# A change to a kernel

A Trainium2 kernel in raw Bass. Each change is traced through the code before it is run; then its result is given, and at the end why.

## The inputs

From the reference program:

~~~python
D_MODEL = 1024
BATCH = 1
SEQ = 256
DEPTH = 2
N_MEM = 256
D_MIX = D_MODEL
NSA_HEADS = 8
NSA_KV_HEADS = 2
NSA_GROUP = NSA_HEADS // NSA_KV_HEADS
HEAD_DIM = 64
D_NSA = NSA_HEADS * HEAD_DIM
D_KV = NSA_KV_HEADS * HEAD_DIM
ROT_DIM = HEAD_DIM // 4
ROPE_THETA = 500000.0
CMP_BLOCK = 32
CMP_STRIDE = 16
CMP_HIDDEN = 256
SEL_BLOCK = 64
SEL_TOPN = 16
WINDOW = 512
Q_BLOCK = 128
D_CONV = D_MIX // 4
CONV_WIDTH = 31
D_POOL = D_MIX // 4
POOL_WINDOWS = (2, 4, 8, 16)
POOL_GROUP = D_POOL // len(POOL_WINDOWS)
IN_SPLITS = (D_NSA,) + (D_KV,) * 6 + (3 * NSA_HEADS, D_CONV, D_CONV, D_POOL)
IN_OFFSETS = tuple(int(v) for v in np.cumsum(IN_SPLITS)[:-1])
D_IN = sum(IN_SPLITS)
XA_HEADS = 4
XA_HEAD_DIM = D_MODEL // XA_HEADS
PEER_HEADS = 8
PEER_KEYS = 128
PEER_EXPERTS = PEER_KEYS ** 2
PEER_QDIM = 256
PEER_HALF = PEER_QDIM // 2
PEER_TOPK = 16
TOKEN_CHUNK = 128
EPS = 1e-6
NEG = -1e30
FORCE = 1e4
kernel_name = 'hymba_style_nsa_conv_pool_peer_block'
~~~

The reference program's inputs, by name, type and shape:

~~~text
x: float32 [1, 256, 1024]
mem: float32 [1, 256, 1024]
positions: int32 [1, 256]
norm_mix_g: float32 [2, 1024]
w_in: float32 [2, 1024, 2072]
cmp_pe: float32 [2, 2, 32, 64]
cmp_w1: float32 [2, 2, 2048, 256]
cmp_w2: float32 [2, 2, 256, 64]
conv_w: float32 [2, 31, 256]
conv_b: float32 [2, 256]
conv_ln_g: float32 [2, 256]
conv_ln_b: float32 [2, 256]
conv_pw_w: float32 [2, 256, 256]
conv_pw_b: float32 [2, 256]
pool_w: float32 [2, 4, 64, 64]
pool_scale: float32 [2, 256]
w_out: float32 [2, 1024, 1024]
norm_xa_g: float32 [2, 1024]
norm_mem_g: float32 [2, 1024]
xa_wq: float32 [2, 1024, 1024]
xa_wkv: float32 [2, 1024, 2048]
xa_wo: float32 [2, 1024, 1024]
norm_ffn_g: float32 [2, 1024]
peer_wq: float32 [2, 1024, 2048]
peer_subkeys: float32 [2, 2, 128, 128]
peer_u: float32 [2, 16384, 1024]
peer_v: float32 [2, 16384, 1024]
final_g: float32 [1024]
~~~

## The kernel

This version passes the check below. Parts that the changes do not touch are left out, as marked.

~~~python
from contextlib import ExitStack
import math
import numpy as np
import concourse.bass as bass
from concourse import mybir
F32 = mybir.dt.float32
I32 = mybir.dt.int32
U32 = mybir.dt.uint32
ALU = mybir.AluOpType
ACT = mybir.ActivationFunctionType
AX = mybir.AxisListType
P = 128
D = 1024
KC = D // P
TILES = 2
S = TILES * P
DEPTH = 2
STAGES = DEPTH * TILES
N_MEM = 256
HEADS, KV_HEADS, HD = 8, 2, 64
CMP_BLOCK, CMP_STRIDE, CMP_HIDDEN = 32, 16, 256
N_CMP = (S - CMP_BLOCK) // CMP_STRIDE + 1
NC = 16
CONV_W = 31
HIST = CONV_W - 1
POOL_WINDOWS = (2, 4, 8, 16)
XH = 4
PH, PK, TOPK = 8, 128, 16
# ... lines 29 to 34 left out
HALF = ROT // 2
# ... lines 36 to 38 left out
BPE = 5
BDV = B - BPE
BLK = 512
# ... lines 42 to 58 left out
BLOCKS = ["ab", "zq", "zk1", "zk2", "ck", "cv", "wo0", "wo1", "xq0", "xq1", "xo0", "xo1", "pq0", "pq1", "pq2", "pq3"]
MEM_BLOCKS = ["mk0", "mk1", "mv0", "mv1"]
WHERE = {n: i for i, n in enumerate(BLOCKS + MEM_BLOCKS)}
STEP_JOBS = {
    "mem_norm": ["MT0", "MT1", "MT2", "MT3"], "mix_norm": ["NT0", "NT1"], "ab": ["AB"], "zq": ["ZQ"], "zk1": ["ZK1"],
# ... lines 64 to 72 stand in the diff
    "mem_kv4": ["MV0"], "mem_kv5": ["MV1"], "mem_kv6": ["MV2"], "mem_kv7": ["MV3"],
    "ffn_norm": ["NF0", "NF1"], "pq0": ["PQ0"], "pq1": ["PQ1"], "pq2": ["PQ2"], "pq3": ["PQ3"],
    "sub_scores0": ["PK0"], "sub_scores1": ["PK1"], "sub_scores2": ["PK2"], "sub_scores3": ["PK3"],
}
JOB_BLOCKS = {"AB": ["ab"], "ZQ": ["zq"], "ZK1": ["zk1"], "ZK2": ["zk2"], "HID": ["ck", "cv"], "WO0": ["wo0"],
              "WO1": ["wo1"], "XQ0": ["xq0"], "XQ1": ["xq1"], "XW0": ["xo0"], "XW1": ["xo1"], "PQ0": ["pq0"],
              "PQ1": ["pq1"], "PQ2": ["pq2"], "PQ3": ["pq3"], "MK0": ["mk0"], "MK2": ["mk1"], "MV0": ["mv0"],
# ... lines 80 to 108 stand in the diff
LAST_PLAN = ["rank1", "rank_pairs1", "gates1", "look_up1", "rank2", "rank_pairs2", "gates2", "look_up2", "rank3",
             "rank_pairs3", "gates3", "look_up3"]
def turns(vector, tensor):
    return {"vector": vector, "scalar": vector, "tensor": tensor}
TURNS = turns({"rank_pairs1": 1, "mix_norm": 1, "conv_in": 1, "cmp_hidden": 1, "conv2": 1, "cmp_scores": 1,
# ... lines 114 to 130 left out
ROUNDER = 1.5 * 2 ** 23
SIGNALS = [
# ... lines 133 to 139 stand in the diff
    "k_turned", "v_kept", "pool_kept", "cmp_hidden", "cmp_exp", "cmp_turned", "sel_exp", "sel_turned", "win_exp",
    "win_turned", "pool_mean", "conv_std", "conv_exp", "cat_ready", "xq_ready", "xs_exp", "xs_turned", "xo_ready",
# ... lines 142 to 146 left out
def build_program(nc, a):
    with ExitStack() as ctx:
        def sb(name, shape, dt=F32):
            return ctx.enter_context(nc.sbuf_tensor(name, shape, dt))
        def psum(name, shape):
            return ctx.enter_context(nc.psum_tensor(name, shape, F32))
# ... lines 153 to 159 left out
        h_t = sb("h_t", [P, KC, P])
        area1 = sb("area1", [P, 2048])
        area2 = sb("area2", [P, 2048])
        area3 = sb("area3", [P, 2048])
        kv_t = sb("kv_t", [P, 4, S + NC])
        kv_n = sb("kv_n", [P, TILES * 256])
# ... lines 166 to 169 left out
        cmp_vb = sb("cmp_vb", [P, HEADS, HD])
        p_cmp = sb("p_cmp", [P, HEADS, NC])
        pt_cmp = sb("pt_cmp", [P, P])
# ... lines 173 to 190 left out
        gates = sb("gates", [P, 24])
        st = sb("st", [P, 96])
# ... lines 193 to 200 left out
        half_v = sb("half_v", [P, 16, TOPK])
        top_v = sb("top_v", [P, PH, TOPK])
# ... lines 203 to 208 stand in the diff
        x_probs = area1[:, 0:XH * N_MEM].rearrange("p (h k) -> p h k", h=XH)
        half_s = area1[:, :].rearrange("p (j n) -> p j n", j=16)
        cmp_in = area2[:, 0:1024].rearrange("p (k c n) -> p k c n", k=2, c=16)
        probs_t = area2[:, :].rearrange("p (h c t) -> p h c t", h=HEADS, c=2)
        xprobs_t = area2[:, 0:1024].rearrange("p (h c t) -> p h c t", h=XH, c=2)
        mem_g_area = area2[:, :].rearrange("p (c m) -> p c m", c=KC)
        pq_t = area2[:, :].rearrange("p (j t) -> p j t", j=16)
        z = area3[:, 0:ZW]
# ... lines 217 to 223 stand in the diff
        xo_t = cat_t
        u_landed = [ctx.enter_context(nc.semaphore(f"u_landed{j}")) for j in range(B)]
        v_landed = [ctx.enter_context(nc.semaphore(f"v_landed{j}")) for j in range(B)]
        sems = {n: ctx.enter_context(nc.semaphore(n)) for n in SIGNALS}
        w_landed = [ctx.enter_context(nc.semaphore(f"w_landed{j}")) for j in range(RING)]
        filled = [ctx.enter_context(nc.semaphore(f"bank_filled{j}")) for j in range(BANKS)]
        drained = [ctx.enter_context(nc.semaphore(f"bank_drained{j}")) for j in range(BANKS)]
# ... lines 231 to 235 left out
        def tile_const(name, lo=0, n=None):
            at, w = TC[name]
            return tcon[:, at + lo:at + (w if n is None else lo + n)]
        def stage(dense, experts, mem_layer=None, first=False, last=False):
# ... lines 240 to 256 left out
            def bank_of(job):
                return bank[at[job] % BANKS]
            def wait_filled(eng, job):
                eng.wait_ge(filled[at[job] % BANKS], at[job] // BANKS + 1)
            def wait_drained(eng, job):
                eng.wait_ge(drained[at[job] % BANKS], at[job] // BANKS + 1)
            def drain(ins, job):
                ins.then_inc(drained[at[job] % BANKS], 1)
# ... lines 265 to 301 left out
            with nc.Block(no_gpsimd_drain=not last) as block:
# ... lines 303 to 386 left out
                def _(dve):
# ... lines 388 to 501 left out
                    def conv_taps(lo, hi):
# ... lines 503 to 514 left out
                        if hi == CONV_W:
                            dve.sem_inc(sems["conv_out"], 1)
                    def rope():
                        dve.wait_ge(sems["z_copied"], 3)
                        turn = [z[:, 0:1280].rearrange("p (h d) -> p h d", h=20)[:, :, i * HALF:(i + 1) * HALF]
# ... lines 520 to 526 left out
                        v.tensor_tensor(turn[1], rope_tmp[2], rope_tmp[3], ALU.add).then_inc(sems["kv_rope_done"], 1)
# ... lines 528 to 532 left out
                    def cmp_inputs():
                        dve.wait_ge(sems["k_turned"], 1)
                        at_pe, _ = SMALL["pe"]
                        for kind in range(2):
                            for kvh in range(KV_HEADS):
                                rows = slice(kvh * HD, (kvh + 1) * HD)
                                for half in range(2):
                                    out = cmp_in[half * HD:(half + 1) * HD, kind, :, kvh * NC:(kvh + 1) * NC]
                                    for hi in range(2):
# ... lines 542 to 544 left out
                                        v.tensor_tensor(
                                            out[:, hi * 8:hi * 8 + 8, :], tok,
                                            smalls[rows, pe_at:pe_at + 8].unsqueeze(2).to_broadcast([HD, 8, NC]),
                                            ALU.add).then_inc(sems["cmp_in_built"], 1)
                    def cmp_kv():
# ... lines 550 to 556 stand in the diff
                                [P, KV_HEADS, 4, HD]), ALU.mult)
                        drain(ins, "KC")
                    def score_pairs(prefix, signal):
                        for i in range(4):
# ... lines 561 to 563 left out
                            ins = v.scalar_tensor_tensor(
                                out=probs[:, h0:h0 + 2, :], in0=bank_of(job)[:, :].rearrange("p (h k) -> p h k", h=2),
                                scalar=HD ** -0.5, in1=tile_const("causal").unsqueeze(1).to_broadcast([P, 2, S]),
                                op0=ALU.mult, op1=ALU.add)
                            drain(ins, job)
# ... lines 569 to 582 stand in the diff
                            wait_filled(dve, job)
                            ins = v.scalar_tensor_tensor(
                                out=p_cmp[:, 4 * i:4 * i + 4, :],
                                in0=bank_of(job)[:, 0:4 * NC].rearrange("p (h n) -> p h n", h=4),
                                scalar=HD ** -0.5, in1=tile_const("cadd").unsqueeze(1).to_broadcast([P, 4, NC]),
                                op0=ALU.mult, op1=ALU.add)
                            drain(ins, job)
                            wait_drained(dve, job)
                        step(v.tensor_reduce(st[:, 16:24], p_cmp[:, :, :], AX.X, ALU.max, negate=True))
                        v.tensor_tensor(p_cmp[:, :, :], p_cmp[:, :, :],
                                        st[:, 16:24].unsqueeze(2).to_broadcast([P, HEADS, NC]), ALU.add).then_inc(
                                            sems["cmp_max_taken"], 1)
# ... lines 595 to 620 stand in the diff
                        step(v.bn_stats(st[:, 64:70], ct))
                        step(v.bn_aggr(st[:, 70:72], st[:, 64:70]))
                        v.tensor_scalar(st[:, 72:73], st[:, 71:72], EPS, None, ALU.add).then_inc(sems["conv_var"], 1)
                        dve.wait_ge(sems["conv_std"], 1)
                        step(v.reciprocal(st[:, 74:75], st[:, 73:74]))
                        ins = v.tensor_scalar(conv_u[:, :, :].rearrange("p g t -> p (g t)"), ct, st[:, 70:71],
                                              st[:, 74:75], ALU.subtract, ALU.mult)
                        drain(ins, "CT")
                    def conv_act():
                        wait_filled(dve, "CB")
                        for g in range(2):
                            ins = v.tensor_scalar(conv[:, g, :], bank_of("CB")[:, g * P:(g + 1) * P],
# ... lines 633 to 635 left out
                            else:
                                drain(ins, "CB")
                        step.settle()
                        wait_drained(dve, "CB")
                        dve.sem_inc(sems["conv_affine"], 1)
                    def conv_silu():
# ... lines 642 to 644 left out
                        v.tensor_tensor(conv_u[:, :, :], conv[:, :, :], conv_e[:, :, :], ALU.mult).then_inc(
                            sems["conv_silu"], 1)
                    def add_to_x(job, i, signal):
                        cols = xs[:, bass.ds(tile * D + i * BLK, BLK)]
                        wait_filled(dve, job)
                        drain(v.tensor_tensor(cols, cols, bank_of(job)[:, :], ALU.add), job)
                        wait_drained(dve, job)
                        dve.sem_inc(sems[signal], 1)
                    def xa_norm():
# ... lines 654 to 716 left out
                    def look_up(q):
# ... lines 718 to 732 left out
                        v.tensor_tensor(idx[:, 32 * q:32 * q + 32].rearrange("p (h k) -> p h k", h=2), e_hi,
                                        pos_f, ALU.add).then_inc(sems["routed" if q else "first_routed"], 1)
# ... lines 735 to 741 left out
                    steps = {
                        "start": start, "rope_tables": rope_tables, "mem_norm": mem_norm, "mem_gain": mem_gain,
                        "mix_norm": mix_norm, "conv_in": conv_in, "conv0": lambda: conv_taps(taps[0], taps[1]),
                        "conv1": lambda: conv_taps(taps[1], taps[2]), "conv2": lambda: conv_taps(taps[2], taps[3]),
# ... lines 746 to 753 stand in the diff
                        "xo0": lambda: add_to_x("XW0", 0, "x_attended"),
                        "xo1": lambda: add_to_x("XW1", 1, "x_attended"),
# ... lines 756 to 765 left out
                    if last:
                        dve.wait_ge(sems["ffn_gain_loaded"], 16)
                        for t in range(TILES):
                            rows = xs[:, t * D:(t + 1) * D]
                            dve.wait_ge(sems["norm_squares"], t + 1)
                            v.tensor_scalar(st[:, 1:2], st[:, 0:1], 1.0 / D, EPS, ALU.mult, ALU.add).then_inc(
# ... lines 772 to 774 left out
                            v.scalar_tensor_tensor(out=rows, in0=rows, scalar=st[:, 3:4], in1=h_ffn[:, :],
                                                   op0=ALU.mult, op1=ALU.mult).then_inc(sems["out_ready"], 1)
                            dve.wait_ge(sems["out_ready"], t + 1)
                @block.scalar
                def _(act):
                    s = nc.scalar
                    step = Steps(act, sems["scalar_step"])
                    def expert_batch(b, half):
# ... lines 783 to 785 left out
                        for j in range(BPE):
                            act.wait_ge(sems["v_free_pe"], b * BPE + j + 1)
                            s.activation(diag[:, half * BPE + j, :], ident[:, :], ACT.Copy,
                                         scale=wgt_b[:, j:j + 1]).then_inc(sems["diag_done"], 1)
# ... lines 790 to 805 left out
                    def copy_bank(out, job, signal=None, func=ACT.Copy, cols=None, view=None, **kw):
                        wait_filled(act, job)
                        src = bank_of(job)[:, 0:cols] if cols else bank_of(job)[:, :]
                        if view:
                            src = view(src)
                        drain(s.activation(out, src, func, **kw), job)
                        if signal:
                            wait_drained(act, job)
                            act.sem_inc(sems[signal], 1)
                    def c_t(n):
                        return lambda ap: ap.rearrange("p (c t) -> p c t", c=n)
# ... lines 817 to 838 left out
                    def conv_in():
                        wait_filled(act, "AB")
                        s.activation(conv_e[:, :, :], bank_of("AB")[:, 256:512].rearrange("p (g t) -> p g t", g=2),
                                     ACT.Exp, scale=-1.0).then_inc(sems["b_exp"], 1)
# ... lines 843 to 846 left out
                    def turn_kv():
# ... lines 848 to 850 left out
                        s.activation(kv_n[:, bass.ds(tile * 256, 256)].rearrange("p (k d) -> p k d", k=2),
                                     z[:, ZC["vs"]:ZC["vs"] + 512].rearrange("p (k d) -> p k d", k=2)[:, :, 0:P],
                                     ACT.Copy).then_inc(sems["v_kept"], 1)
                        copy_bank(pool_m[:, :, :], "PM", "pool_mean", cols=256, view=c_t(2))
                        s.activation(pool_prev[:, :], z[:, ZC["pool"]:ZC["pool"] + 256], ACT.Copy).then_inc(
                            sems["pool_kept"], 1)
                    def cmp_hidden():
                        wait_filled(act, "HID")
                        drain(s.activation(hid_rows[0:32, :], bank_of("HID")[0:32, :], ACT.Gelu_apprx_tanh), "HID")
                    def cmp_hidden_turn():
                        wait_filled(act, "HT")
                        hid = bank_of("HT")
                        s.activation(hid_k[:, :, :], hid[:, 0:64].rearrange("p (c n) -> p c n", c=2),
                                     ACT.Copy).then_inc(sems["cmp_hidden"], 1)
                        ins = s.activation(hid_v,
                                           hid[:, 64:128].rearrange("p (c n) -> p c n", c=4).unsqueeze(2).to_broadcast(
                                               [P, 4, HEADS, NC]), ACT.Copy)
                        drain(ins, "HT")
                    def exp_heads(scored, done, col):
                        for i in range(4):
                            act.wait_ge(sems[scored], i + 1)
                            for k in range(2):
# ... lines 873 to 878 stand in the diff
                    def turn_probs(prefix, signal):
                        for i in range(4):
# ... lines 881 to 888 stand in the diff
                    def conv_act():
                        act.wait_ge(sems["conv_affine"], 1)
                        s.activation(conv_e[:, :, :], conv[:, :, :], ACT.Exp, scale=-1.0).then_inc(sems["conv_exp"], 1)
                    def small_branches():
                        for job, lo, func, arg, by in (("PY", 6, ACT.Copy, "scale", "psc"),
                                                       ("PW", 4, ACT.Identity, "bias", "pwb")):
                            wait_filled(act, job)
                            for i in range(2):
                                ins = s.activation(cat_t[:, lo + i, :], bank_of(job)[:, i * P:(i + 1) * P], func,
                                                   **{arg: small(by, i, 1)})
                                if i == 0:
                                    step.mark(ins)
                                else:
                                    drain(ins, job)
                        step.settle()
                        for job in ("PY", "PW"):
                            wait_drained(act, job)
                    def xa_scores():
                        for i in range(2):
                            act.wait_ge(sems["xs_max"], i + 1)
                            job = f"XS{i}"
                            for k in range(2):
                                h = 2 * i + k
                                ins = s.activation(x_probs[:, h, :], bank_of(job)[:, k * N_MEM:(k + 1) * N_MEM],
                                                   ACT.Exp, bias=st[:, 16 + h:17 + h], scale=(D // XH) ** -0.5,
                                                   accum_out=st[:, 20 + h:21 + h])
                                if k == 0:
                                    ins.then_inc(sems["xs_exp"], 1)
                                else:
                                    drain(ins, job)
                                    wait_drained(act, job)
                                    act.sem_inc(sems["xs_exp"], 1)
                    def xa_turn():
# ... lines 922 to 924 left out
                    def xa_out():
                        for i in range(2):
                            copy_bank(xo_t[:, 4 * i:4 * i + 4, :], f"XO{i}", "xo_ready", view=c_t(4))
                    def xa_norm():
# ... lines 929 to 941 left out
                    def gate_exps(q):
                        act.wait_ge(sems["experts_ranked"], ranked(q))
                        cols = gate[:, 32 * q:32 * q + 32]
                        s.activation(cols, cols, ACT.Exp).then_inc(sems["gate_exps"], 1)
                    def start():
                        if last:
                            s.activation(junk, xs[:, 0:D], ACT.Square, accum_out=st[:, 0:1]).then_inc(
                                sems["norm_squares"], 1)
                    steps = {
# ... lines 951 to 953 left out
                        "branch_gates": lambda: copy_bank(gates[:, :], "GT", "gate_exp", func=ACT.Exp, cols=24,
                                                          scale=-1.0),
                        "turn_kv": turn_kv, "cmp_hidden": cmp_hidden,
                        "cmp_hidden_turn": cmp_hidden_turn,
                        "sel_scores": lambda: exp_heads("sel_scored", "sel_exp", 40), "cmp_scores": cmp_scores,
                        "cmp_probs": lambda: copy_bank(pt_cmp[:, :], "TCM", "cmp_turned", cols=P),
# ... lines 960 to 966 stand in the diff
                    for i in range(2):
                        steps[f"xq{i}"] = lambda i=i: copy_bank(xq_t[:, 4 * i:4 * i + 4, :], f"XQ{i}", "xq_ready",
                                                                view=c_t(4))
# ... lines 970 to 976 left out
                    if last:
                        for t in range(TILES):
                            if t == 1:
                                act.wait_ge(sems["experts_added"], 1)
                                act.wait_ge(sems["out_ready"], 1)
                                s.activation(junk, xs[:, D:2 * D], ACT.Square, accum_out=st[:, 0:1]).then_inc(
# ... lines 983 to 986 left out
                def _(pe):
                    def expert_batch(b, half):
                        for j in range(BPE):
                            pe.wait_ge(v_landed[j], landed(b))
                            pe.wait_ge(sems["diag_done"], b * BPE + j + 1)
                            for c in range(2):
                                mm = pe.matmul(acc_pe[:, c * 512:(c + 1) * 512], diag[:, half * BPE + j, :],
                                               v_rows[:, j, c * 512:(c + 1) * 512], start=False, stop=False,
                                               skip_group_check=True)
                            mm.then_inc(sems["v_free_pe"], 1)
                    def open_job(job):
                        if at[job] >= BANKS:
                            pe.wait_ge(drained[at[job] % BANKS], at[job] // BANKS)
                        return bank_of(job)
                    def close_job(mm, job):
                        mm.then_inc(filled[at[job] % BANKS], 1)
# ... lines 1003 to 1005 left out
                    def turn(job, sources):
                        out = open_job(job)
                        for i, src in enumerate(sources):
                            mm = pe.transpose(out[:, i * P:(i + 1) * P], src, ident[:, :])
                        close_job(mm, job)
                    def product(out, pairs):
                        for i, (lhs, rhs) in enumerate(pairs):
                            mm = pe.matmul(out, lhs, rhs, start=(i == 0), stop=(i == len(pairs) - 1))
                        return mm
# ... lines 1015 to 1085 left out
                    def cmp_hidden_turn():
                        wait_drained(pe, "HID")
                        out = open_job("HT")
                        for i in range(4):
                            mm = pe.transpose(out[:, i * 32:(i + 1) * 32], hid_rows[0:32, i * P:(i + 1) * P],
                                              ident[0:32, 0:32])
                        close_job(mm, "HT")
                    def cmp_kv():
# ... lines 1094 to 1100 left out
                        for kvh in range(KV_HEADS):
                            mm = product(out[:, NC + kvh * HD:NC + (kvh + 1) * HD],
# ... lines 1103 to 1107 left out
                    def scores(prefix, kind):
                        pe.wait_ge(sems["q_turned"], 1)
                        pe.wait_ge(sems["k_turned"], 1)
                        for i in range(4):
                            out = open_job(f"{prefix}{i}")
                            for k in range(2):
                                h = (i % 2) * 4 + 2 * (i // 2) + k
                                mm = product(out[:, k * S:(k + 1) * S],
                                             [(q_t[head_rows(h), h % 4, :], kv_t[head_rows(h), kind, 0:S])])
                            close_job(mm, f"{prefix}{i}")
                    def cmp_scores():
                        wait_drained(pe, "KC")
                        for i in range(2):
                            out = open_job(f"SC{i}")
                            for k in range(4):
                                h = 4 * i + k
                                mm = product(out[:, k * NC:(k + 1) * NC],
# ... lines 1125 to 1152 stand in the diff
                    def conv_act():
                        wait_drained(pe, "CT")
                        turn("CB", [conv_u[:, g, :] for g in range(2)])
                    def small_branches():
# ... lines 1157 to 1159 left out
                        for i in range(2):
                            mm = product(out[:, i * P:(i + 1) * P], [(pbd[:, i, :], pool_m[:, i, :])])
                        close_job(mm, "PY")
                        pe.wait_ge(sems["conv_silu"], 1)
                        out = open_job("PW")
                        pw = small("pw").rearrange("p (c n) -> p c n", c=2)
                        for o in range(2):
# ... lines 1167 to 1175 stand in the diff
                    def xa_scores():
                        pe.wait_ge(sems["xq_ready"], 2)
                        if first:
                            pe.wait_ge(sems["mem_k_ready"], 4)
                        for i in range(2):
                            out = open_job(f"XS{i}")
                            for k in range(2):
                                h = 2 * i + k
                                mm = product(out[:, k * N_MEM:(k + 1) * N_MEM],
                                             [(xq_t[:, 2 * h + c, :], mem_k[:, 2 * h + c, :]) for c in range(2)])
                            close_job(mm, f"XS{i}")
                    def xa_turn():
# ... lines 1188 to 1191 left out
                    def xa_out():
# ... lines 1193 to 1195 left out
                        for i in range(2):
                            out = open_job(f"XO{i}")
                            for k in range(4):
                                o = 4 * i + k
                                mm = product(out[:, k * P:(k + 1) * P],
# ... lines 1201 to 1203 left out
                    def xo(i):
                        pe.wait_ge(sems["xo_ready"], 2)
                        rows_product(f"XW{i}", need_weights(f"xo{i}"), xo_t)
                    def sub_scores(i):
# ... lines 1208 to 1210 left out
                        for k in range(4):
                            j = 4 * i + k
                            mm = product(out[:, k * P:(k + 1) * P], [(pq_t[:, j, :], subk[:, j % 2, :])])
                        close_job(mm, f"PK{i}")
                    def start():
                        if experts is not None:
                            for _ in range(2 * BPE):
                                pe.sem_inc(sems["v_free_pe"], 1)
# ... lines 1219 to 1221 left out
                    steps = {
# ... lines 1223 to 1226 left out
                        "zk1": lambda: rows_product("ZK1", need_weights("zk1"), h_t),
                        "zk2": lambda: rows_product("ZK2", need_weights("zk2"), h_t),
# ... lines 1229 to 1239 stand in the diff
                    for i in range(2):
                        steps[f"wo{i}"] = lambda i=i: wo(i)
                        steps[f"xq{i}"] = lambda i=i: cols_product(f"XQ{i}", need_weights(f"xq{i}"))
                        steps[f"xo{i}"] = lambda i=i: xo(i)
# ... lines 1244 to 1271 left out
        put(tile, "cvalid", ok)
# ... lines 1273 to 1285 left out
def kernel(**inputs):
    import concourse.bacc as _bacc
    from concourse.bass_utils import run_bass_kernel_spmd as _run
    given = {n: np.asarray(v) for n, v in inputs.items()}
# ... lines 1290 to 1292 left out
    for l in range(DEPTH):
        def put_block(name, w):
            blocks[l * len(WHERE) + WHERE[name]] = columns(w).reshape(P, -1)
        def put(name, value):
            at, w = SMALL[name]
# ... lines 1298 to 1309 stand in the diff
                put_block(f"{name}{i}", w[:, i * BLK:(i + 1) * BLK])
        put("w2", given["cmp_w2"][l].reshape(2, 2, P, HD).transpose(2, 0, 1, 3))
        pe = given["cmp_pe"][l].reshape(2, 16, 2, HD).transpose(3, 0, 2, 1)
        put("pe", np.concatenate([pe, pe], 0))
# ... lines 1314 to 1325 left out
    fixed = np.concatenate([
        head_mask, np.tile(np.arange(TOPK, dtype=np.float32), (P, 1)), np.tile(freqs, (P, 1)),
        given["norm_mem_g"].reshape(DEPTH, KC, P).transpose(2, 0, 1).reshape(P, DEPTH * KC)], 1)
    arrays = {
# ... lines 1330 to 1334 left out
        "ffn_gain": np.tile(given["norm_ffn_g"][:, None, :], (1, P, 1)),
        "final_gain": np.tile(given["final_g"][None, :], (P, 1)),
# ... lines 1337 to 1349 left out
~~~

## The check

Each version is built for the chip and then run in the instruction-level simulator with its race detector on. The run must end, and the outputs must be finite and agree with the reference within bounds. A version can fail by a data race, a semaphore race, a deadlock, NaN or inf, wrong values, a read of memory that it has not written, or a refusal by the build. The simulator fills memory that was never written with NaN and refuses most reads of bytes that still belong to an earlier tile.

## Change 1, to the kernel above

~~~diff
--- before.py
+++ after.py
@@ -64,9 +64,9 @@
     "zk2": ["ZK2"], "branch_gates": ["GT"], "turn_kv": ["KT", "QT", "PM"], "cmp_hidden": ["HID"],
     "cmp_hidden_turn": ["HT"], "cmp_kv": ["KC"],
     "sel_scores": ["SS0", "SS1", "SS2", "SS3"], "cmp_scores": ["SC0", "SC1"], "cmp_probs": ["TCM"],
-    "sel_turn": ["TS0", "TS1", "TS2", "TS3"], "cmp_out": ["OC"], "sel_out": ["OS"],
-    "win_scores": ["SW0", "SW1", "SW2", "SW3"], "win_turn": ["TW0", "TW1", "TW2", "TW3"], "win_out": ["OW"],
-    "conv_norm": ["CT"], "conv_act": ["CB"], "small_branches": ["PY", "PW"], "mix_turn": ["OT"], "wo0": ["WO0"],
+    "sel_turn": ["TS0", "TS1", "TS2", "TS3"],
+    "win_scores": ["SW0", "SW1", "SW2", "SW3"], "win_turn": ["TW0", "TW1", "TW2", "TW3"],
+    "conv_norm": ["CT"], "conv_act": ["CB"], "small_branches": ["PY", "PW"], "wo0": ["WO0"],
     "wo1": ["WO1"], "xa_norm": ["NX0", "NX1"], "xq0": ["XQ0"], "xq1": ["XQ1"], "xa_scores": ["XS0", "XS1"],
     "xa_turn": ["XT0", "XT1"], "xa_out": ["XO0", "XO1"], "xo0": ["XW0"], "xo1": ["XW1"],
     "mem_kv0": ["MK0"], "mem_kv1": ["MK1"], "mem_kv2": ["MK2"], "mem_kv3": ["MK3"],
@@ -80,29 +80,28 @@
               "MV2": ["mv1"]}
 LAST_USE = {b: job for job, names in JOB_BLOCKS.items() for b in names}
 LAST_USE.update({"mk0": "MK1", "mk1": "MK3", "mv0": "MV1", "mv1": "MV3"})
-BANKS = 4
+BANKS = 3
 PLAN = ["rank1", "rank_pairs1", "look_up1", "gates1", "rank2", "mix_norm", "zq", "ab", "rank_pairs2", "gates2",
         "conv_in", "look_up2", "zk1", "zk2", "conv0", "rope", "branch_gates", "rank3", "turn_kv", "conv1",
         "rank_pairs3", "look_up3", "gates3", "cmp_in", "cmp_hidden", "cmp_hidden_turn", "conv2", "cmp_kv",
-        "cmp_scores", "sel_scores", "cmp_probs", "conv3", "cmp_out", "sel_turn", "win_scores", "sel_out",
-        "conv_norm", "win_turn", "conv_act", "conv_silu", "win_out", "small_branches", "mix_turn", "wo0", "wo1",
+        "cmp_scores", "sel_scores", "cmp_probs", "conv3", "cmp_out", "sel_weights", "sel_turn", "win_scores", "sel_out",
+        "conv_norm", "win_weights", "win_turn", "conv_act", "conv_silu", "win_out", "small_branches", "wo0", "wo1",
         "xa_norm", "xq0", "xq1", "xa_scores", "xa_turn", "xa_out", "xo0", "xo1", "ffn_norm", "pq0", "sub_scores0",
         "rank0", "pq1", "pq2", "sub_scores1", "rank_pairs0", "pq3", "sub_scores2", "look_up0", "gates0",
         "sub_scores3"]
 MEM_PLAN = ["rank1", "mix_norm", "ab", "rank_pairs1", "gates1", "look_up1", "rank2", "conv_in", "rank_pairs2",
             "conv0", "conv1", "zq", "look_up2", "gates2", "zk1", "conv2", "zk2", "rope", "rank3", "turn_kv",
             "rank_pairs3", "cmp_in", "branch_gates", "gates3", "look_up3", "cmp_hidden", "cmp_hidden_turn",
-            "cmp_kv", "conv3", "cmp_scores", "sel_scores", "sel_turn", "cmp_probs", "conv_norm", "conv_act",
-            "cmp_out", "conv_silu", "sel_out", "win_scores", "small_branches", "win_turn", "win_out", "mix_turn",
-            "wo0", "wo1", "xa_norm", "xq0", "xq1", "xa_scores", "xa_turn", "xa_out", "mem_gain", "xo0", "mem_kv0",
+            "cmp_kv", "conv3", "cmp_scores", "sel_scores", "sel_weights", "sel_turn", "cmp_probs", "conv_norm", "conv_act",
+            "cmp_out", "conv_silu", "sel_out", "win_scores", "small_branches", "win_weights", "win_turn", "win_out", "wo0", "wo1", "xa_norm", "xq0", "xq1", "xa_scores", "xa_turn", "xa_out", "mem_gain", "xo0", "mem_kv0",
             "mem_kv1", "mem_kv2", "mem_kv3", "mem_kv4", "mem_kv5", "xo1", "mem_kv6", "mem_kv7", "ffn_norm", "pq0",
             "sub_scores0", "rank0", "pq1", "pq2", "sub_scores1", "sub_scores2", "rank_pairs0", "gates0", "look_up0",
             "pq3", "sub_scores3"]
 FIRST_PLAN = ["mix_norm", "rope_tables", "ab", "conv_in", "zq", "mem_norm", "conv0", "zk1", "conv1", "mem_gain",
               "zk2", "rope", "turn_kv", "cmp_in", "branch_gates", "cmp_hidden", "cmp_hidden_turn", "cmp_kv",
-              "sel_scores", "conv2", "mem_kv0", "sel_turn", "mem_kv1", "conv3", "cmp_scores", "conv_norm",
+              "sel_scores", "conv2", "mem_kv0", "sel_weights", "sel_turn", "mem_kv1", "conv3", "cmp_scores", "conv_norm",
               "mem_kv2", "cmp_probs", "mem_kv3", "win_scores", "mem_kv4", "cmp_out", "conv_act", "sel_out",
-              "win_turn", "mem_kv5", "conv_silu", "win_out", "small_branches", "mix_turn", "wo0", "wo1",
+              "win_weights", "win_turn", "mem_kv5", "conv_silu", "win_out", "small_branches", "wo0", "wo1",
               "keep_warm_xa", "xa_norm", "xq0", "xq1", "xa_scores", "mem_kv6", "xa_turn", "mem_kv7", "xa_out", "xo0",
               "xo1", "keep_warm_ffn", "ffn_norm", "pq0", "sub_scores0", "rank0", "rank_pairs0", "look_up0", "pq1",
               "gates0", "pq2", "sub_scores1", "pq3", "sub_scores2", "sub_scores3"]
@@ -133,7 +132,7 @@
     "tile_consts_loaded", "smalls_loaded", "fixed_loaded", "ident_loaded", "mem_loaded", "ffn_gain_loaded",
     "x_loaded", "x_later_loaded", "out_stored",
     "vector_step", "kv_rope_done", "cmp_in_built", "h_scaled", "cmp_max_taken", "cmp_probs_ready",
-    "sel_scored", "win_scored", "o_mixed", "conv_out", "conv_var", "conv_affine", "conv_silu",
+    "sel_scored", "win_scored", "sel_gated", "win_gated", "sel_weighed", "win_weighed", "sel_summed", "o_mixed", "conv_out", "conv_var", "conv_affine", "conv_silu",
     "x_mixed", "x_attended", "norm_var", "norm_rstd", "xs_max", "xs_probs", "experts_ranked", "mem_gained",
     "rope_reduced", "zeroed", "routed",
     "scalar_step", "norm_squares", "norm_std", "x_normed", "z_copied", "gate_exp", "b_exp", "q_turned",
@@ -203,6 +202,7 @@
         top_p = sb("top_p", [P, PH, TOPK], U32)
         h_ps = psum("h_ps", [P, D])
         acc_pe = psum("acc_pe", [P, D])
+        o_ps = psum("o_ps", [P, BLK])
         bank = [psum(f"bank{i}", [P, BLK]) for i in range(BANKS)]
         x_n = area2[:, 0:D]
         probs = area1[:, :].rearrange("p (h k) -> p h k", h=HEADS)
@@ -217,7 +217,6 @@
         xq_t = area3[:, 0:D].rearrange("p (c t) -> p c t", c=KC)
         hid_rows = area2[:, 1536:2048]
         hid_v = area2[:, 1024:1536].rearrange("p (c h n) -> p c h n", c=4, h=HEADS)
-        o_sum, o_one = area3[:, 1024:1536], area3[:, 1536:2048]
         junk = h_t[:, :, :].rearrange("p c t -> p (c t)")
         cat_t = h_t
         rope_tmp = [area2[:, 1024 + 160 * i:1184 + 160 * i].rearrange("p (h d) -> p h d", h=20) for i in range(4)]
@@ -550,7 +549,7 @@
                         wait_filled(dve, "KC")
                         step.mark(v.tensor_copy(cmp_kt[:, :], bank_of("KC")[:, 0:NC]))
                         ins = v.tensor_tensor(
-                            cmp_vb[:, :, :].rearrange("p (k g) d -> p k g d", k=KV_HEADS),
+                            cmp_vb[:, :, :].rearrange("p (g k) d -> p k g d", k=KV_HEADS),
                             bank_of("KC")[:, NC:NC + P].rearrange("p (k d) -> p k d", k=KV_HEADS).unsqueeze(2)
                             .to_broadcast([P, KV_HEADS, 4, HD]),
                             head_mask.rearrange("p (k g) -> p k g", k=KV_HEADS).unsqueeze(3).to_broadcast(
@@ -569,14 +568,16 @@
                             wait_drained(dve, job)
                             v.tensor_reduce(st[:, 8 + h0:8 + h0 + 2], probs[:, h0:h0 + 2, :], AX.X, ALU.max,
                                             negate=True).then_inc(sems[signal], 1)
-                    def gated(branch, sums):
-                        co = st[:, 32:40]
+                    def gated(branch, sums, signal):
+                        co = st[:, 80 + 8 * (branch % 2):88 + 8 * (branch % 2)]
                         step(v.reciprocal(co, sums))
-                        step(v.tensor_tensor(co, co, gates[:, :].rearrange("p (h b) -> p h b", b=3)[:, :, branch],
-                                             ALU.mult))
-                        return co.unsqueeze(2).to_broadcast([P, HEADS, HD])
-                    def heads_of(t):
-                        return t.rearrange("p (h d) -> p h d", h=HEADS)
+                        ins = v.tensor_tensor(co, co, gates[:, :].rearrange("p (h b) -> p h b", b=3)[:, :, branch],
+                                              ALU.mult)
+                        if signal:
+                            ins.then_inc(sems[signal], 1)
+                        else:
+                            step(ins)
+                        return co
                     def cmp_scores():
                         for i in range(2):
                             job = f"SC{i}"
@@ -595,26 +596,22 @@
                     def cmp_probs():
                         dve.wait_ge(sems["cmp_exp"], 1)
                         step(v.tensor_reduce(st[:, 24:32], p_cmp[:, :, :], AX.X, ALU.add))
+                        step(v.tensor_tensor(p_cmp[:, :, :], p_cmp[:, :, :],
+                                             tile_const("cvalid").unsqueeze(1).to_broadcast([P, HEADS, NC]),
+                                             ALU.mult))
+                        co = gated(0, st[:, 24:32], None)
                         v.tensor_tensor(p_cmp[:, :, :], p_cmp[:, :, :],
-                                        tile_const("cvalid").unsqueeze(1).to_broadcast([P, HEADS, NC]),
+                                        co.unsqueeze(2).to_broadcast([P, HEADS, NC]),
                                         ALU.mult).then_inc(sems["cmp_probs_ready"], 1)
-                    def branch_out(job, branch, sums, out):
-                        co = gated(branch, sums)
-                        wait_filled(dve, job)
-                        ins = v.tensor_tensor(heads_of(out), heads_of(bank_of(job)[:, :]), co, ALU.mult)
-                        drain(ins, job)
-                        wait_drained(dve, job)
-                    def sel_out():
+                    def sel_weights():
                         dve.wait_ge(sems["sel_exp"], HEADS)
-                        branch_out("OS", 1, st[:, 40:48], o_one)
-                        step(v.tensor_tensor(o_sum, o_sum, o_one, ALU.add))
+                        gated(1, st[:, 40:48], "sel_gated")
                     def win_scores():
                         wait_filled(dve, "TS3")
                         score_pairs("SW", "win_scored")
-                    def win_out():
+                    def win_weights():
                         dve.wait_ge(sems["win_exp"], HEADS)
-                        branch_out("OW", 2, st[:, 48:56], o_one)
-                        v.tensor_tensor(o_sum, o_sum, o_one, ALU.add).then_inc(sems["o_mixed"], 1)
+                        gated(2, st[:, 48:56], "win_gated")
                     def conv_norm():
                         wait_filled(dve, "CT")
                         ct = bank_of("CT")[:, 0:256]
@@ -746,8 +743,8 @@
                         "conv3": lambda: conv_taps(taps[3], taps[4]), "rope": rope, "branch_gates": branch_gates,
                         "cmp_in": cmp_inputs, "cmp_kv": cmp_kv,
                         "sel_scores": lambda: score_pairs("SS", "sel_scored"), "cmp_scores": cmp_scores,
-                        "cmp_probs": cmp_probs, "cmp_out": lambda: branch_out("OC", 0, st[:, 24:32], o_sum),
-                        "sel_out": sel_out, "win_scores": win_scores, "win_out": win_out,
+                        "cmp_probs": cmp_probs, "sel_weights": sel_weights, "win_scores": win_scores,
+                        "win_weights": win_weights,
                         "conv_norm": conv_norm, "conv_act": conv_act, "conv_silu": conv_silu,
                         "wo0": lambda: add_to_x("WO0", 0, "x_mixed"), "wo1": lambda: add_to_x("WO1", 1, "x_mixed"),
                         "xa_norm": xa_norm, "xa_scores": xa_scores, "xa_turn": xa_probs,
@@ -873,6 +870,11 @@
                                 h = (i % 2) * 4 + 2 * (i // 2) + k
                                 s.activation(probs[:, h, :], probs[:, h, :], ACT.Exp, bias=st[:, 8 + h:9 + h],
                                              accum_out=st[:, col + h:col + h + 1]).then_inc(sems[done], 1)
+                    def weigh_heads(gated, done, col):
+                        act.wait_ge(sems[gated], 1)
+                        for h in range(HEADS):
+                            s.activation(probs[:, h, :], probs[:, h, :], ACT.Copy,
+                                         scale=st[:, col + h:col + h + 1]).then_inc(sems[done], 1)
                     def cmp_scores():
                         act.wait_ge(sems["cmp_max_taken"], 1)
                         s.activation(p_cmp[:, :, :], p_cmp[:, :, :], ACT.Exp).then_inc(sems["cmp_exp"], 1)
@@ -881,8 +883,12 @@
                             copy_bank(probs_t[:, 2 * i:2 * i + 2, :, :].rearrange("p h c t -> p (h c) t"),
                                       f"{prefix}{i}", signal, view=c_t(4))
                     def win_turn():
-                        wait_filled(act, "OS")
+                        act.wait_ge(sems["sel_summed"], 1)
                         turn_probs("TW", "win_turned")
+                    def mix_out():
+                        act.wait_ge(sems["o_mixed"], 1)
+                        s.activation(cat_t[:, 0:4, :], o_ps[:, :].rearrange("p (g t) -> p g t", g=4),
+                                     ACT.Copy).then_inc(sems["cat_ready"], 1)
                     def conv_norm():
                         act.wait_ge(sems["conv_var"], 1)
                         s.activation(st[:, 73:74], st[:, 72:73], ACT.Sqrt).then_inc(sems["conv_std"], 1)
@@ -960,7 +966,8 @@
                         "sel_turn": lambda: turn_probs("TS", "sel_turned"),
                         "win_scores": lambda: exp_heads("win_scored", "win_exp", 48), "win_turn": win_turn,
                         "conv_norm": conv_norm, "conv_act": conv_act, "small_branches": small_branches,
-                        "mix_turn": lambda: copy_bank(cat_t[:, 0:4, :], "OT", "cat_ready", view=c_t(4)),
+                        "win_out": mix_out, "sel_weights": lambda: weigh_heads("sel_gated", "sel_weighed", 88),
+                        "win_weights": lambda: weigh_heads("win_gated", "win_weighed", 80),
                         "xa_norm": xa_norm, "xa_scores": xa_scores, "xa_turn": xa_turn, "xa_out": xa_out,
                         "ffn_norm": ffn_norm,
                     }
@@ -1125,28 +1132,29 @@
                                              [(q_t[head_rows(h), k, :], cmp_kt[head_rows(h), :])])
                             close_job(mm, f"SC{i}")
                     def turn_probs(prefix, done):
-                        order = [(i % 2) * 4 + 2 * (i // 2) + k for i in range(4) for k in range(2)]
                         for i in range(4):
                             h = [2 * i, 2 * i + 1]
-                            pe.wait_ge(sems[done], max(order.index(n) for n in h) + 1)
+                            pe.wait_ge(sems[done], 2 * i + 2)
                             turn(f"{prefix}{i}", [probs[:, n, c * P:(c + 1) * P] for n in h for c in range(2)])
-                    def weighted(job, kind, turned):
+                    def weighted(kind, turned, signal):
                         pe.wait_ge(sems[turned], 4)
                         pe.wait_ge(sems["v_kept"], 1)
-                        out = open_job(job)
-                        for h in range(HEADS):
-                            cols = kind * P + (h // 4) * HD
-                            mm = product(out[:, h * HD:(h + 1) * HD],
-                                         [(probs_t[:, h, c, :], kv_n[:, c * 256 + cols:c * 256 + cols + HD])
-                                          for c in range(2)])
-                        close_job(mm, job)
+                        for c in range(2):
+                            for k in range(KV_HEADS):
+                                cols = c * 256 + kind * P + k * HD
+                                mm = pe.matmul(o_ps[k * HD:(k + 1) * HD, :], kv_n[:, cols:cols + HD],
+                                               probs_t[:, 4 * k:4 * k + 4, c, :], start=False,
+                                               stop=(kind == 1 and c == 1), skip_group_check=True)
+                        mm.then_inc(sems[signal], 1)
                     def cmp_probs():
                         pe.wait_ge(sems["cmp_probs_ready"], 1)
                         turn("TCM", [p_cmp[:, :, :].rearrange("p h n -> p (h n)")])
                     def cmp_out():
                         pe.wait_ge(sems["cmp_turned"], 1)
-                        close_job(product(open_job("OC")[:, :],
-                                          [(pt_cmp[:, :], cmp_vb[:, :, :].rearrange("p h d -> p (h d)"))]), "OC")
+                        vb = cmp_vb[:, :, :].rearrange("p (g k) d -> p g (k d)", k=KV_HEADS)
+                        for g in range(4):
+                            pe.matmul(o_ps[:, g * P:(g + 1) * P], vb[:, g, :], pt_cmp[:, :], start=True, stop=False,
+                                      skip_group_check=True)
                     def conv_norm():
                         pe.wait_ge(sems["conv_out"], 1)
                         turn("CT", [conv[:, g, :] for g in range(2)])
@@ -1167,9 +1175,6 @@
                             mm = product(out[:, o * P:(o + 1) * P],
                                          [(pw[:, c, o * P:(o + 1) * P], conv_u[:, c, :]) for c in range(2)])
                         close_job(mm, "PW")
-                    def mix_turn():
-                        pe.wait_ge(sems["o_mixed"], 1)
-                        turn("OT", [o_sum[:, c * P:(c + 1) * P] for c in range(4)])
                     def wo(i):
                         pe.wait_ge(sems["cat_ready"], 1)
                         rows_product(f"WO{i}", need_weights(f"wo{i}"), cat_t)
@@ -1229,11 +1234,11 @@
                         "branch_gates": gate_products, "turn_kv": turn_kv, "cmp_hidden": cmp_hidden,
                         "cmp_hidden_turn": cmp_hidden_turn,
                         "sel_scores": lambda: scores("SS", 2), "cmp_kv": cmp_kv, "cmp_scores": cmp_scores,
-                        "cmp_probs": cmp_probs, "sel_turn": lambda: turn_probs("TS", "sel_exp"), "cmp_out": cmp_out,
-                        "sel_out": lambda: weighted("OS", 0, "sel_turned"), "win_scores": lambda: scores("SW", 3),
-                        "win_turn": lambda: turn_probs("TW", "win_exp"),
-                        "win_out": lambda: weighted("OW", 1, "win_turned"), "conv_norm": conv_norm,
-                        "conv_act": conv_act, "small_branches": small_branches, "mix_turn": mix_turn,
+                        "cmp_probs": cmp_probs, "sel_turn": lambda: turn_probs("TS", "sel_weighed"), "cmp_out": cmp_out,
+                        "sel_out": lambda: weighted(0, "sel_turned", "sel_summed"), "win_scores": lambda: scores("SW", 3),
+                        "win_turn": lambda: turn_probs("TW", "win_weighed"),
+                        "win_out": lambda: weighted(1, "win_turned", "o_mixed"), "conv_norm": conv_norm,
+                        "conv_act": conv_act, "small_branches": small_branches,
                         "xa_norm": lambda: tile_turned(["NX0", "NX1"]), "xa_scores": xa_scores, "xa_turn": xa_turn,
                         "xa_out": xa_out, "ffn_norm": lambda: tile_turned(["NF0", "NF1"]),
                     }
@@ -1298,12 +1303,15 @@
             smalls[l, :, at:at + w] = np.asarray(value).reshape(P, w)
         w_in = given["w_in"][l]
         put_block("zq", w_in[:, 0:512].reshape(D, KV_HEADS, 4, HD).transpose(0, 2, 1, 3).reshape(D, 512))
+        w_out = given["w_out"][l]
+        w_out = np.concatenate([w_out[0:512].reshape(KV_HEADS, 4, HD, D).transpose(1, 0, 2, 3).reshape(512, D),
+                                w_out[512:]], 0)
         put_block("zk1", w_in[:, 512:1024])
         put_block("zk2", np.concatenate([w_in[:, 1024:1280], w_in[:, 1816:2072]], 1))
         put_block("ab", w_in[:, 1304:1816])
         put_block("ck", given["cmp_w1"][l, 0])
         put_block("cv", given["cmp_w1"][l, 1])
-        for name, w, n in (("wo", given["w_out"][l], 2), ("xq", given["xa_wq"][l], 2), ("xo", given["xa_wo"][l], 2),
+        for name, w, n in (("wo", w_out, 2), ("xq", given["xa_wq"][l], 2), ("xo", given["xa_wo"][l], 2),
                            ("pq", given["peer_wq"][l], 4), ("mk", given["xa_wkv"][l][:, 0:D], 2),
                            ("mv", given["xa_wkv"][l][:, D:2 * D], 2)):
             for i in range(n):
~~~

### Trace

1. The diff, hunk by hunk.
- `STEP_JOBS`: jobs OC, OS, OW and OT go.
- `BANKS` 4 to 3. Plans gain `sel_weights` and `win_weights` and lose `mix_turn`.
- `SIGNALS`: `sel_gated`, `win_gated`, `sel_weighed`, `win_weighed`, `sel_summed`.
- PSUM `o_ps` [128, 512] is added; `o_sum`, `o_one` go.
- `cmp_vb` is stored in (g k) order.
- `gated` writes `st` 80:88 or 88:96; compressed probabilities are weighted on Vector.
- Scalar gains `weigh_heads` and `mix_out`; `win_turn` waits `sel_summed`.
- Tensor: `turn_probs` counts, `weighted` and `cmp_out` into `o_ps`, `mix_turn` removed.
- Host: the first 512 rows of `w_out` are permuted.

2. PSUM space. `h_ps` and `acc_pe` are 1024 fp32 each, 2 banks each. `o_ps` is 1 bank and `bank` is 3. The sum is 2+2+1+3 = 8, exactly the eight banks. It fits.

3. Bank ring. With 3 banks, job n waits for the drain of job n-3. SS0..SS3: SS3 waits for SS0, which Vector drains by itself in `score_pairs`. TS3 waits for TS0, drained by Scalar's copies. PW waits `conv_silu`, which follows `conv_affine` and `conv_exp`, both downstream of the already filled CB. No cycle shows in these. The full numbering with `TURNS` is left out.

4. Layout of the compressed branch. `cmp_vb` slot g*2+k holds V of kv head k times the mask of head 4k+g. `vb[:, g, :]` is [128, (k d)], so the matmul with `pt_cmp` gives partitions k*64+d and columns g*128+t. `weighted` writes partitions k*64..k*64+63 with `probs_t[:, 4 * k:4 * k + 4, c, :]`, 4*128 = 512 columns, head 4k+g at block g. The two agree. `w_out` rows go from (k g d) to (g k d), matching chunk g, row k*64+d. Layout closes.

5. Weights. `gated(1, ...)` writes columns 88:96 and Scalar reads at col 88. `gated(2, ...)` writes 80:88 and Scalar reads at 80. Branch 0 also uses 80:88, but its reader is Vector's multiply, behind `step(ins)`, and Vector's own `wait_drained(dve, job)` in `win_scores`, which follows `cmp_probs` and precedes `win_weights` in all three plans, covers that read before `gated(2, ...)` writes. `gates` is made by `branch_gates`, earlier in all three plans. `st` has 96 columns, so 88:96 is in bounds. Any other uses of 80:96 would be in left-out lines.

6. Reads of `probs`. Vector waits `sel_exp` >= 8, then signals `sel_gated`; Scalar waits 1 and scales heads 0..7 in order, with 8 increments. Tensor waits 2, 4, 6, 8 for TS0..TS3. Head 7 is covered at TS3. The next `probs` write, `win_scores`, waits `wait_filled(dve, "TS3")`, after the last transpose. This closes.

7. Reuse of `probs_t`. TW copies overwrite what the selected-branch matmuls read. Does Scalar wait for them? `act.wait_ge(sems["sel_summed"], 1)` is met by the last of four matmuls, and matmuls complete in program order. Closed.

8. `o_ps` accumulation. `cmp_out` issues four matmuls, g = 0..3, each `start=True`, on 128 partitions and 128 columns of one bank. The Trainium skill's PSUM page says that a first-flagged matmul clears the written bits of the whole 2 KiB bank on every quadrant it writes. After g=0, bits 0:128 are set. After g=1 only 128:256. After g=3 only 384:512. Data in 0:384 remains, but with clear bits.

9. The next write to that bank is `weighted` with `start=False`: c=0, k=0 covers partitions 0:64, k=1 covers 64:128. In columns 0:384 the bit is clear, so each overwrites and the compressed result of g = 0, 1, 2 is lost. In 384:512 it accumulates. The c=1 pair and the four window matmuls then add. Six of eight heads lose the compressed branch. This is a certain arithmetic fault, raised by no check (`skip_group_check=True`), visible only in the final comparison.

10. Scalar reading `o_ps`. `mix_out` waits `o_mixed`, incremented by the last window matmul. The next stage's `cmp_out` follows in a later block, well after `cat_ready`. No bank conflict shows.

11. `cat_t`, now in detail. It has eight chunks. `mix_out` writes `cat_t[:, 0:4, :]`. `small_branches` writes `cat_t[:, lo + i, :]` with lo 6 (PY) then 4 (PW), so chunks 4..7. Tensor's `wo` waits only `pe.wait_ge(sems["cat_ready"], 1)` and then calls `rows_product` with `cat_t`, which contracts over all of D.

12. Before the change Scalar ran `small_branches`, with `step.settle()` and waits for its drains, and only then `mix_turn`, which raised `cat_ready`. That made `cat_ready` cover chunks 4..7. `mix_turn` is gone, and `cat_ready` is raised in Scalar's `win_out`. In `PLAN` the order is "win_out", "small_branches", "wo0"; in `FIRST_PLAN` it is the same. So in these plans `cat_ready` reaches 1 before Scalar writes chunks 4..7.

13. Is another wait on Tensor's path closing this? Tensor fills PY, waits `conv_silu`, fills PW and enters `wo0`. Take PY = n and PW = n+1, so WO0 = n+2. `open_job` waits for the drain of n-1, neither PY nor PW. Weight arrival concerns the DMA only. WO1 = n+3 does wait for PY's drain, but WO0 comes first, and PW's drain is required only by n+4. Scalar starts PW's copies only once PW is filled, which is the moment Tensor moves on. Nothing orders these writes before WO0's reads of chunks 4 and 5.

14. In `MEM_PLAN` `small_branches` precedes `win_turn` and `win_out`, so there its settle runs before `cat_ready`. That plan closes; the other two do not. `TURNS` could shift steps, but its deciding lines are left out, and the printed plan order has the release before the writes.

15. Ranking. Two faults stand. The unordered access to `cat_t` occurs in the first stage under `FIRST_PLAN`: Scalar writes chunks 4..7 while Tensor's WO0 reads them. The race detector meets that during the run. The cleared written bits give wrong attention sums, noticed only when outputs are compared. The forecast is a data race on `cat_t`, with wrong values behind it.

Verdict before the run: it fails with a data race (chance of passing: 3 in 100).

### Result

The version failed with a data race.

~~~text
RaceCondition: Single-core race (core 0)
READ(h_t) without proper synchronization with prior op WRITE(h_t) which is Activation instruction #81, but this READ is only synchronized with Activation instructions through #80.
Prior Instruction I-806 : ACT Activation wait:S[bank_filled2]>=15 out=[dt.float32@h_t_set+768:[[1024, 128], [1, 128]]] in=[dt.float32@bank2_set:[[512, 128], [1, 128]], 0, dt.float32@smalls_set+390:[[1633, 128], [1, 1]], 0] func=ActivationFunctionType.Copy  update:S[scalar_step]++1
Current Instruction I-1322 :  PE Matmult out=[dt.float32@bank1_set:[[512, 128], [1, 512]]] in=[dt.float32@w_ring_set+7168:[[8192, 128], [1, 512]], dt.float32@h_t_set+768:[[1024, 128], [1, 128]]] start_tensor_calc=False stop_tensor_calc=False tile_size=(128, 128) tile_position=(0, 0) 
~~~

## Trying a fix

Steps 11 to 13 found it: Activation #81, I-806, writes `cat_t` chunk 6 (`h_t` offset 768) from PY, while Matmult I-1322 is ordered through #80 only. Both writers must be counted before `wo`. The written-bit clearing of steps 8 and 9 is mended too.

~~~diff
--- before.py
+++ after.py
@@ -910,4 +910,5 @@
                         for job in ("PY", "PW"):
                             wait_drained(act, job)
+                        act.sem_inc(sems["cat_ready"], 1)
                     def xa_scores():
                         for i in range(2):
@@ -1154,5 +1155,5 @@
                         vb = cmp_vb[:, :, :].rearrange("p (g k) d -> p g (k d)", k=KV_HEADS)
                         for g in range(4):
-                            pe.matmul(o_ps[:, g * P:(g + 1) * P], vb[:, g, :], pt_cmp[:, :], start=True, stop=False,
+                            pe.matmul(o_ps[:, g * P:(g + 1) * P], vb[:, g, :], pt_cmp[:, :], start=(g == 0), stop=False,
                                       skip_group_check=True)
                     def conv_norm():
@@ -1177,5 +1178,5 @@
                         close_job(mm, "PW")
                     def wo(i):
-                        pe.wait_ge(sems["cat_ready"], 1)
+                        pe.wait_ge(sems["cat_ready"], 2)
                         rows_product(f"WO{i}", need_weights(f"wo{i}"), cat_t)
                     def xa_scores():
~~~

Two `cat_ready` increments, one after `mix_out` and one after the settled small branches, cover all eight chunks in either plan order. PY and PW are filled before `wo0`, so the count of 2 brings no cycle. Only g = 0 clears the bank's bits; g = 1 to 3 overwrite cleared columns and later matmuls add. The remaining risk is an unseen use of `cat_ready` or `st` columns 80 to 95, or another hidden ordering fault. Chance of passing: 77 in 100.

The patched version passed the check.

The race detector reported no race in this run; the patched version was not run on a chip. The patch cures the fault: `cat_ready` at 2 needs both writers. It gives up the overlap of WO0's products over chunks 0 to 3 with Scalar's small branches. The only printed wait on `cat_ready` is in `wo`. The `start=(g == 0)` hunk was not tested alone, so the run does not prove it needed.

## Why change 1 failed

The rule is the checker's: a read must be ordered, by a wait, an explicit drain or a barrier, after every write that it reads, and a signal covers only the writes completed before it is raised. Before the change, `mix_turn` stood on Scalar's queue behind the settle and both drain waits of `small_branches`. After it, `mix_out` raises `cat_ready` in Scalar's `win_out`, which `PLAN` and `FIRST_PLAN` put ahead of `small_branches`. The Trainium skill's architecture page calls unsynchronized access between engines a real hazard, so a chip could read stale chunks (not run).

The trace in hindsight. The forecast was right. Steps 11 to 13 decided it. The reported pair is on chunk 6, which PY's first copy writes; step 13 shows that WO0 does not wait for PY's drain. Its ring count fits the message: banks 2, 0, 1 for PY, PW, WO0. A `FIRST_PLAN` count puts PY at index 44, hence bank 2 and fill 15, supporting step 15's first stage, `TURNS` aside.

The fault of steps 8 and 9 never showed in a result, since the race ended the failing run and the patched version mends both at once. Its `start=(g == 0)` clears the bank's bits once, so that the other blocks overwrite and `weighted` adds to all four. Steps 3 and 5 left doubts to left-out lines; the passing run met no fault there.

To carry over. When a change moves or removes the step that raises a ready signal, list every write that the signal covered. Check in each plan that the reader's waits still cover each of them, through the signal's new place, a higher count or another signal.
